# A change to a kernel

A Trainium2 kernel in raw Bass. Each change is traced through the code before it is run; then its result is given, and at the end why.

## The inputs

From the reference program:

~~~python
D_MODEL = 2048
BATCH = 1
SEQ = 1024
DEPTH = 1
D_MIX = D_MODEL
HEAD_DIM = 64
RWKV_WIDTH = D_MIX // 2
RWKV_HEADS = RWKV_WIDTH // HEAD_DIM
DECAY_LORA = 64
ICLR_LORA = 64
ATTN_WIDTH = D_MIX - RWKV_WIDTH
ATTN_Q_HEADS = ATTN_WIDTH // HEAD_DIM
GQA_GROUP = 8
ATTN_KV_HEADS = ATTN_Q_HEADS // GQA_GROUP
KV_WIDTH = ATTN_KV_HEADS * HEAD_DIM
WINDOW = 128
BLOCK = 128
RMS_EPS = 1e-5
LNX_EPS = 64e-5
NEG_INF = -1e30
RWKV_COLS = 4 * RWKV_WIDTH + DECAY_LORA + ICLR_LORA
ATTN_COLS = 2 * ATTN_WIDTH + 2 * KV_WIDTH
IN_COLS = RWKV_COLS + ATTN_COLS
kernel_name = "hymba_rwkv7_swa_sink_alibi_block"
_drawn_inputs = setup_inputs
def setup_inputs(seed: int = 0) -> dict:
    key = jax.random.key(seed)
    ks = jax.random.split(key, 20)
    f32 = jnp.float32
    L = DEPTH
    x = jax.random.normal(ks[0], (BATCH, SEQ, D_MODEL), f32)
    norm_gain = 1.0 + 0.05 * jax.random.normal(ks[1], (L, D_MODEL), f32)
    w_in = jax.random.normal(ks[2], (L, D_MODEL, IN_COLS), f32) * D_MODEL ** -0.5
    mu_rwkv = jax.random.uniform(ks[3], (L, RWKV_COLS), f32)
    w0 = jax.random.uniform(ks[4], (L, RWKV_WIDTH), f32, minval=-4.0, maxval=1.0)
    w_up = jax.random.normal(ks[5], (L, DECAY_LORA, RWKV_WIDTH), f32) * 0.5 * DECAY_LORA ** -0.5
    a0 = 0.5 * jax.random.normal(ks[6], (L, RWKV_WIDTH), f32)
    a_up = jax.random.normal(ks[7], (L, ICLR_LORA, RWKV_WIDTH), f32) * 0.5 * ICLR_LORA ** -0.5
    k_k = 0.85 + 0.05 * jax.random.normal(ks[8], (L, RWKV_WIDTH), f32)
    k_a = 1.0 + 0.05 * jax.random.normal(ks[9], (L, RWKV_WIDTH), f32)
    r_k = -0.04 + 0.02 * jax.random.normal(ks[10], (L, RWKV_HEADS, HEAD_DIM), f32)
    lnx_gain = 1.0 + 0.05 * jax.random.normal(ks[11], (L, RWKV_WIDTH), f32)
    lnx_bias = 0.01 * jax.random.normal(ks[12], (L, RWKV_WIDTH), f32)
    attn_sinks = 0.5 * jax.random.normal(ks[13], (L, ATTN_Q_HEADS), f32)
    w_out = jax.random.normal(ks[14], (L, D_MIX, D_MODEL), f32) * D_MIX ** -0.5
    final_gain = 1.0 + 0.05 * jax.random.normal(ks[15], (D_MODEL,), f32)
    return {"x": x, "norm_gain": norm_gain, "w_in": w_in, "mu_rwkv": mu_rwkv, "w0": w0,
            "w_up": w_up, "a0": a0, "a_up": a_up, "k_k": k_k, "k_a": k_a, "r_k": r_k,
            "lnx_gain": lnx_gain, "lnx_bias": lnx_bias, "attn_sinks": attn_sinks,
            "w_out": w_out, "final_gain": final_gain}
def setup_inputs(seed=0):
    import zlib
    import numpy as np
    out = dict(_drawn_inputs(seed))
    spreads = {}
    factors = {'w_up': 4.345,
     'k_k': 32.098,
     'k_a': 3.496,
     'r_k': 4.218,
     'lnx_gain': 3.563,
     'lnx_bias': 26.272,
     'attn_sinks': 6.888}
    for name, (base, spread) in spreads.items():
        noise = np.random.default_rng([zlib.crc32(name.encode()), seed]).standard_normal(out[name].shape)
        drawn = base * np.exp(spread * noise) if base else spread * noise
        out[name] = __import__('jax').numpy.asarray(drawn.astype(out[name].dtype))
    for name, factor in factors.items():
        out[name] = (out[name] * factor).astype(out[name].dtype)
    return out
~~~

## The kernel

This version passes the check below. Parts that the changes do not touch are left out, as marked.

~~~python
import math
from contextlib import ExitStack
import concourse.bass as bass
import numpy as np
from concourse import mybir
F32 = mybir.dt.float32
F32R = mybir.dt.float32r
U8 = mybir.dt.uint8
ALU = mybir.AluOpType
ACT = mybir.ActivationFunctionType
AX = mybir.AxisListType.X
P = 128
T = 1024
D = 2048
KC = D // P
HD = 64
PAIRS = 8
HEADS = 2 * PAIRS
LORA = 64
# ... lines 20 to 24 left out
C = 64
BT = 128
SUB = 32
SETS = 4
OWN = SUB // SETS
HALF = T // 2
SB = BT // 2
KEYS = BT + SB
NB = HALF // BT
NCH = HALF // C
BH = 2 * NB
# ... lines 36 to 42 left out
INTERVALS = 2 * PAIRS
# ... lines 44 to 49 left out
RAW, SPLIT, STAGE, SECOND = 3, 5, 5, 3
# ... lines 51 to 62 left out
def constants():
# ... lines 64 to 66 left out
    t["ident"] = (r == c)
    t["same_head"] = (r // HD == c // HD)
    t["mean"] = np.full((128, 128), 1.0 / D)
    s, u = r % C, np.arange(C)[None, :]
    t["amask"] = np.concatenate([s <= u, s < u, s < u, s <= u], axis=1)
    key = np.arange(KEYS)[None, :]
    d = BT + r % SB - key
    t["dist"] = np.where((d >= 0) & (d < BT), d, 1e33)
    t["dist0"] = np.where((d >= 0) & (d < BT) & (key + r - r % SB >= BT), d, 1e33)
# ... lines 76 to 88 left out
def quarter_at(gq):
    s, part_ = divmod(gq, 4)
    for first in IN_TURN:
        if first <= s < first + 2:
            part_, second = divmod(gq - 4 * first, 2)
            return first + second, part_
# ... lines 95 to 100 stand in the diff
    return slice(0, C) if c == 0 else slice(C, 2 * C)
def head_rows(hh):
    return slice(hh * HD, (hh + 1) * HD)
TURNS = ((0, 0), (1, 1), (0, 1), (1, 0))
def many(ap, n):
    return ap.unsqueeze(1).broadcast_to([ap.shape[0], n, ap.shape[1]])
def program(nc, io, scr):
    with ExitStack() as ctx:
# ... lines 109 to 124 left out
        own_stage = [sb(f"stage{i}", [P, HALF]) for i in range(3)]
# ... lines 126 to 128 left out
        decay = sb("decay", [P, NCH, C + 1])
# ... lines 130 to 143 left out
        qr = sb("qr", [P, NB, 4, C])
        v = sb("v", [P, HALF])
        q = sb("q", [P, HALF])
        sa = sb("sa", [P, HALF])
        gs = sb("gs", [P, HALF])
        bs = sb("bs", [P, HALF])
        kw = sb("kw", [P, 2, BT + T])
        va = sb("va", [P, 1 + T // BT, P])
        vs = sb("vs", [P, NB + 2, HD])
# ... lines 153 to 156 left out
        kkt, kkt_r = with_rounded("kkt", [P, BH, C])
# ... lines 158 to 160 left out
        xt = sb("xt", [P, BH, C])
        ym = sb("ym", [P, BH, C])
        zs, zs_r = with_rounded("zs", [P, BH, C])
        wr, wr_r = with_rounded("wr", [P, BH, C])
        score = sb("score", [P, 4, 2 * BT])
        pt = sb("pt", [P, 2, HALF])
        state = sb("state", [P, PAIRS, HD])
        states = sb("states", [P, NCH + 1, HD])
        sub_ident = sb("sub_ident", [P, SUB * OWN])
        y = ym[:].rearrange("p (b h) d -> p b h d", h=2)
        ysq = zs
        hs = wr[:].rearrange("p (b h) d -> p b h d", h=2)
        score_at = score[:].rearrange("p x t -> p (x t)")[:, 0:4 * KEYS]
# ... lines 174 to 179 stand in the diff
        sq = [a, s1]
        stage = [[own_stage[0][:], own_stage[1][:], own_stage[2][:], k, sw]] * 3
        kw_f = kw[:].rearrange("p v t -> p (v t)")
        stage.append([own_stage[0][:], own_stage[1][:], own_stage[2][:], kw_f[:, 0:HALF], kw_f[:, HALF:2 * HALF]])
        second = [late[:, i] for i in range(SECOND)]
        second_sq = [score[:, 0:2].rearrange("p f t -> p (f t)"), score[:, 2:4].rearrange("p f t -> p (f t)")]
        sq_sum = pt[:, 0]
# ... lines 187 to 189 left out
        flat = [z[:].rearrange("p b t -> p (b t)") for z in (xt, ym, zs, wr, kkt)]
# ... lines 191 to 193 left out
        xn = [[work[:, i] for i in range(8)] + [late[:, i] for i in range(8)],
              flat + [q[:], sa[:], gs[:], bs[:], score_f[:, 0], score_f[:, 1],
                      pt[:, 0], pt[:, 1]]]
        psum = ctx.enter_context(nc.psum_tensor("psum", [P, 8, HALF], F32))
# ... lines 198 to 201 left out
        x_landed = [sem(f"x_landed{i}") for i in range(STAGE)]
# ... lines 203 to 206 left out
        x_high, x_ready, x_squared, sq_used = sem("x_high"), sem("x_ready"), sem("x_squared"), sem("sq_used")
# ... lines 208 to 213 left out
        k_ready, squares, norm_done, inv_ready = sem("k_ready"), sem("squares"), sem("norm_done"), sem("inv_ready")
# ... lines 215 to 220 left out
        t_full, t_read, kkt_full, kkt_read = sem("t_full"), sem("t_read"), sem("kkt_full"), sem("kkt_read")
# ... lines 222 to 224 left out
        s_full, s_read, negmax = sem("s_full"), sem("s_read"), sem("negmax")
        p_ready, p_norm = sem("p_ready"), sem("p_norm")
        pt_full, pt_read = sem("pt_full"), sem("pt_read")
        o_full, mixa_ready, mixa_stored = sem("o_full"), sem("mixa_ready"), sem("mixa_stored")
# ... lines 229 to 246 left out
        def const(name):
            return cst[:, slice(*CONSTS[name])]
# ... lines 249 to 251 left out
        def current(gq):
            return [(j, gq - base(j)) for j in range(INTERVALS + 1) if 0 <= gq - base(j) < TAIL]
        def chunk_group(gq):
            for ph in range(1, 4):
                group, odd = divmod(gq - (4 * FIRST[ph] - 6), 2)
                if 0 <= group < 4 and not odd:
                    return ph, group
            return None
        with nc.Block() as block:
            @block.sync
            def _(sp):
# ... lines 263 to 268 left out
                def load_x(ph, c):
                    x = 16 * ph + c
                    if x >= STAGE:
                        sp.wait_ge(x_ready, x - STAGE + 1)
                    if ph == 0 and c >= STAGE:
# ... lines 274 to 279 stand in the diff
                    if ph < 2:
                        src = io["x_t"][c, :, cols]
                    else:
                        if c < PAIRS:
                            sp.wait_ge(mix_stored, 16 * (PAIRS * (ph - 2) + c + 1))
                        else:
                            sp.wait_ge(mixa_stored, 16 * (PAIRS * (ph - 2) + c - PAIRS + 1))
                        src = scr["MIX"][c, :, cols]
                    sp.dma_start(stage[ph][x % STAGE], src).then_inc(x_landed[x % STAGE], 16)
# ... lines 289 to 296 left out
                def recurrence(i, at):
                    if at == 2:
                        sp.wait_ge(a_read, 2 * i + 2)
                        blocks = scr["L"].rearrange("(x c m s t) -> x c s m t", x=2, c=2, s=SUB, t=SUB)
                        for x in range(2):
                            for c in range(2):
                                first = us_rows(c).start + SUB * x
                                sp.dma_start(blocks[x, c],
                                             am[first:first + SUB, :, :, c, 1 - c, SUB * x:SUB * (x + 1)].rearrange(
# ... lines 306 to 312 left out
                    if at == 12:
                        sp.wait_ge(inv_done, i + 1)
                        sp.dma_start(scr["X"].rearrange("(p f) -> p f", p=HD), sub_io[0:HD, 0]).then_inc(x_out, 16)
                        sp.wait_ge(sub_done, i + 1)
                        rows = scr["XT"].rearrange("(p j q s) -> q p j s", j=OWN, q=SETS, s=SUB)
                        for q_ in range(SETS):
                            sp.dma_start(rows[q_], sub_xt[q_::SETS]).then_inc(xt_out, 16)
                        sp.wait_ge(x_out, 16 * (i + 1))
                        columns = scr["X"].rearrange("(c m s j) -> c s m j", c=2, s=SUB, j=OWN)
                        for c in range(2):
                            first = us_rows(c).start
                            sp.dma_start(sub_io[first:first + SUB, 0].rearrange("s (m j) -> s m j", j=OWN), columns[c]
                                         ).then_inc(x_back, 16)
                    if at == 13:
                        sp.wait_ge(xt_out, SETS * 16 * (i + 1))
                        sp.wait_ge(u_full, 2 * i)
                        rows = scr["XT"].rearrange("(x m h t s) -> x h t m s", x=2, h=2, t=SUB, s=SUB)
                        for hh in range(2):
                            for x in range(2):
                                first = HD * hh + SUB * x
                                sp.dma_start(xt[first:first + SUB, :, SUB * x:SUB * (x + 1)], rows[x, hh]
                                             ).then_inc(xt_back, 16)
# ... lines 335 to 341 stand in the diff
                        sp.dma_start(scr["MIX"][n, :, cols], ym[:].rearrange("p m t -> p (m t)")
                                     ).then_inc(mix_stored, 16)
                def residual(u):
                    if u >= 2:
                        sp.wait_ge(tile_read, OUT0 + u - 1)
                    else:
                        sp.wait_ge(rkr_ready, INTERVALS)
                        sp.wait_ge(lora_done, 2 * INTERVALS)
                        sp.wait_ge(exps, INTERVALS)
                    h, t = divmod(u, KC)
# ... lines 352 to 403 left out
            def _(pool):
                count = [0]
                def then(ins):
                    ins.then_inc(pool_steps, 1)
                    count[0] += 1
                    pool.wait_ge(pool_steps, count[0])
                def inverses(i):
# ... lines 411 to 417 left out
                    for s in range(SUB - 1):
# ... lines 419 to 423 left out
                        rows = sub_x[:, s + 1:, 0:width]
# ... lines 425 to 433 left out
                def accumulate(u):
                    pool.wait_ge(c_squared, u + 1)
                    if u % KC == 0:
                        pool.wait_ge(t_full, 3 * INTERVALS)
                        pool.wait_ge(bonus_read, INTERVALS)
# ... lines 439 to 461 left out
            def _(act):
                def copy(dst, src, scale=1.0):
                    return nc.scalar.activation(dst, src, ACT.Copy, scale=scale)
                def high(gq):
# ... lines 466 to 468 left out
                    copy(w_hi[gq % SPLIT][:], w_raw[gq % RAW][:]).then_inc(w_high, 1)
                def slices(ph, group):
                    if ph:
                        act.wait_ge(w_used, 4 * (FIRST[ph] - 2) + 2 * group + 2)
                    for c in range(4 * group, 4 * group + 4):
                        x = 16 * ph + c
                        act.wait_ge(x_landed[x % STAGE], 16 * (x // STAGE + 1))
                        scale = par1[:, c:c + 1] if ph < 2 else 1.0
                        copy(x_hi[:, c], stage[ph][x % STAGE], scale).then_inc(x_high, 1)
                        if ph == 0:
                            if c >= 2:
                                act.wait_ge(sq_used, c - 1)
                            nc.scalar.activation(sq[c % 2], stage[0][x % STAGE], ACT.Square).then_inc(x_squared, 1)
# ... lines 482 to 504 left out
                def channels(j, at):
# ... lines 506 to 514 left out
                    if at == 3:
                        act.wait_ge(summed, j + 1)
                        nc.scalar.activation(decay[:, :, 1:C + 1], sw.rearrange("p (c t) -> p c t", t=C),
# ... lines 518 to 525 left out
                    if at == (20 if last_of_half(j) else 22):
                        act.wait_ge(rkr_ready, j + 1)
                        copy(zs_r[:], s1).then_inc(rkr_high, 1)
# ... lines 529 to 534 left out
                def exponentials(i, rnd):
                    act.wait_ge(negmax, 2 * i + rnd + 1)
                    for x in range(4):
                        nc.scalar.activation(prob[:, x], prob[:, x], ACT.Exp, bias=top[:, 1, x:x + 1],
                                             accum_out=top[:, 2, x:x + 1])
# ... lines 540 to 548 stand in the diff
                        for m in range(2):
                            act.wait_ge(t_full, 3 * i + m + 1)
                            copy(late[:, 4 + m], psum[:, 6 + m]).then_inc(t_read, 1)
                        act.wait_ge(t_full, 3 * i + 3)
                        for c in range(2):
                            ins = copy(late[vs_rows(c), 6 + c], psum[vs_rows(c), 2])
                        ins.then_inc(t_read, 1)
                    if at == 6:
                        for c in range(2):
                            act.wait_ge(z_full, i + 1)
                            ins = copy(zs[:, NB * c:NB * (c + 1)].rearrange("p b d -> p (b d)"),
                                       psum[:, 2 + c, 0:NB * C], -1.0)
                        ins.then_inc(z_read, 1)
                    if at == 7:
# ... lines 563 to 576 stand in the diff
                    if at == 25:
                        act.wait_ge(y_centred, i + 1)
                        if i < INTERVALS - 1:
                            act.wait_ge(bonus_done, i + 2)
                        nc.scalar.activation(ysq[:], ym[:], ACT.Square).then_inc(y_squared, 1)
                    if at == 27:
                        act.wait_ge(y_var, i + 1)
                        nc.scalar.activation(stat[:, 1], stat[:, 1], ACT.Sqrt, bias=eps[:, 1:2], scale=1.0 / HD
                                             ).then_inc(y_root, 1)
                def values_by_chunk(i):
                    act.wait_ge(u_full, 2 * i + 1)
                    for c, hh in TURNS:
                        us = us_rows(c)
                        ins = copy(uv[us, c, :, hh], psum[us, 4 + hh, 0:NB * C].rearrange("p (b d) -> p b d", b=NB))
                    ins.then_inc(u_read, 1)
                def chain(i, m):
                    act.wait_ge(state_full, NCH * i + m + 1)
                    dst = states[:, m + 1] if m < NCH - 1 else state[:, i % PAIRS]
                    copy(dst, psum[:, 6, m * HD:(m + 1) * HD], pc[:, i % 2, m:m + 1]).then_inc(state_new, 1)
                def square(u):
                    h, t = divmod(u, KC)
# ... lines 598 to 643 left out
            def _(dve):
                count = [0]
                def then(ins):
                    ins.then_inc(steps, 1)
                    count[0] += 1
                    dve.wait_ge(steps, count[0])
                def low(gq):
# ... lines 651 to 653 left out
                def slices(ph, group):
                    for c in range(4 * group, 4 * group + 4):
# ... lines 656 to 658 left out
                        if ph < 2:
                            ins = nc.vector.scalar_tensor_tensor(x_lo[:, c], src, par1[:, c:c + 1], hi,
                                                                 ALU.mult, ALU.subtract)
                        else:
                            ins = nc.vector.tensor_tensor(x_lo[:, c], src, hi, ALU.subtract)
                        ins.then_inc(x_ready, 1)
# ... lines 665 to 684 left out
                def prepare(gq):
# ... lines 686 to 706 left out
                    if at == 8:
# ... lines 708 to 710 left out
                        cols = slice(BT + h * HALF, BT + (h + 1) * HALF)
# ... lines 712 to 720 left out
                def channels(j, at):
# ... lines 722 to 732 left out
                    if at == 7:
                        dve.wait_ge(exps, j + 1)
                        nc.vector.tensor_copy(pc[:, j % 2], decay[:, :, C])
                        dve.wait_ge(sigma_a, j + 1)
                        dve.wait_ge(t_full, 3 * j)
                        then(nc.vector.scalar_tensor_tensor(sw, k, p(n, "k_k"), a, ALU.mult, ALU.mult))
                        then(nc.vector.tensor_tensor(
                            kb[:, :, 1:3].rearrange("p b s t -> p b (s t)"), sw.rearrange("p (b t) -> p b t", b=NB),
                            grow.rearrange("p (b t) -> p b t", b=NB), ALU.mult))
                    if at == 8:
                        then(nc.vector.tensor_scalar(a, a, 1.0, p(n, "k_a"), ALU.subtract, ALU.mult))
                        then(nc.vector.scalar_tensor_tensor(a, a, 1.0, k, ALU.add, ALU.mult))
                        then(nc.vector.tensor_tensor(kb[:, :, 0:4:3], a.rearrange(chunks, b=NB, c=2),
                                                     grow.rearrange(chunks, b=NB, c=2), ALU.mult))
# ... lines 747 to 750 left out
                    if at == 12:
                        dve.wait_ge(s_full, 2 * j)
                        read_tile(tile_of(j, Q_T), q[:], HD ** -0.5)
# ... lines 754 to 756 left out
                        dve.sem_inc(squares_split, 1)
                    if at == 14:
                        dve.wait_ge(norm_done, j + 1)
                        then(nc.vector.tensor_scalar(grow, psum[:, 3], 1e-24, None, ALU.max))
                        dve.sem_inc(inv_ready, 1)
# ... lines 762 to 768 stand in the diff
                                qr[:, :, 2 - c], k.rearrange(chunks, b=NB, c=2)[:, :, c],
                                decay[:, :, 0:C].rearrange("p (b c) t -> p b c t", c=2)[:, :, c], ALU.mult)
                        then(ins)
                        dve.sem_inc(kk_read, 1)
                    if at == (23 if last_of_half(j) else 16):
                        read_tile(tile_of(j, GA_T), g)
                        dve.sem_inc(ga_ready, 1)
                    if at == (25 if last_of_half(j) else 22):
                        dve.wait_ge(ga_sig, j + 1)
                        dve.wait_ge(mixa_stored, 16 * j)
                        then(nc.vector.tensor_tensor(sa[:], g, sig, ALU.mult))
# ... lines 780 to 789 left out
                    if at == (19 if last_of_half(j) else 21):
                        then(nc.vector.tensor_tensor(
                            qr[:, :, 0:4:3], r.rearrange(chunks, b=NB, c=2),
                            decay[:, :, 1:C + 1].rearrange("p (b c) t -> p b c t", c=2), ALU.mult))
                        then(nc.vector.scalar_tensor_tensor(s1, r, p(n, "r_k"), a, ALU.mult, ALU.mult))
                        dve.sem_inc(rkr_ready, 1)
                    if at == 24:
                        dve.wait_ge(bonus_done, j + 1)
                        then(nc.vector.tensor_tensor(r, v[:], psum[:, 3], ALU.mult))
# ... lines 799 to 808 left out
                def masked(i, half):
                    dve.wait_ge(a_full, 2 * i + half + 1)
                    for hh in range(2):
                        bank = (6, 4)[half] + hh
                        ins = nc.vector.tensor_tensor(
# ... lines 814 to 817 left out
                def softmax_scores(i, rnd):
                    h, n = divmod(i, PAIRS)
                    dve.wait_ge(s_full, 2 * i + rnd + 1)
                    if rnd:
                        dve.wait_ge(pt_full, 2 * i + 1)
                    for hh in range(2):
                        slope = 2.0 ** (-8.0 * (2 * n + hh + 1) / HEADS)
                        for bb in range(2):
                            dist = const("dist0" if h == 0 and rnd == 0 and bb == 0 else "dist")
                            ins = nc.vector.scalar_tensor_tensor(
                                prob[:, 2 * bb + hh], dist, -slope, psum[:, (6, 4)[rnd] + hh,
                                                              bb * KEYS:(bb + 1) * KEYS],
                                ALU.mult, ALU.add)
                    then(ins)
                    dve.sem_inc(s_read, 1)
                def softmax_top(i, rnd):
# ... lines 834 to 837 left out
                    then(nc.vector.scalar_tensor_tensor(top[:, 1].rearrange(pairs, h=2),
                                                        top[:, 0].rearrange(pairs, h=2), -1.0, sink,
                                                        ALU.mult, ALU.min))
# ... lines 841 to 843 left out
                def softmax_norm(i, rnd):
                    dve.wait_ge(p_ready, 2 * i + rnd + 1)
                    then(nc.vector.tensor_tensor(part[:], top[:, 2], top[:, 3], ALU.add))
                    then(nc.vector.reciprocal(part[:], part[:]))
                    for x in range(4):
                        ins = nc.vector.tensor_scalar(prob[:, x], prob[:, x], part[:, x:x + 1], None, ALU.mult)
                    then(ins)
                    dve.sem_inc(p_norm, 1)
                def between_blocks(i):
                    h, n = divmod(i, PAIRS)
                    kv = slice((n // 4) * HD, (n // 4 + 1) * HD)
# ... lines 855 to 869 stand in the diff
                    if lev == 0:
                        dve.wait_ge(mix_stored, 16 * i)
                    for x in range(2):
                        part_ = psum[:, 4 + x, 0:NB * SUB].rearrange("p (b t) -> p b t", b=NB)
                        if lev == 0:
                            ins = nc.vector.tensor_copy(ym[:, NB * x:NB * (x + 1), 0:SUB], part_)
                        else:
                            for c in range(2):
                                first = us_rows(c).start
                                ins = nc.vector.tensor_scalar(xt[HD * x:HD * x + SUB, NB * c:NB * (c + 1), SUB:],
                                                              part_[first:first + SUB], -1.0, None, ALU.mult)
                    then(ins)
                    dve.sem_inc(lev_read, 1)
                def keys_by_chunk(i):
                    dve.wait_ge(u_full, 2 * i + 2)
                    for hh in range(2):
                        ins = nc.vector.tensor_copy(wr[:, hh::2],
                                                    psum[:, 6 + hh, 0:NB * C].rearrange("p (b d) -> p b d", b=NB))
                    then(ins)
                    dve.sem_inc(wr_read, 1)
                def transition(i):
                    dve.wait_ge(mg_full, i + 1)
                    dve.wait_ge(mt_zero, i + 1)
                    for c in range(2):
                        for hh in range(2):
                            rows = slice(hh * HD, (hh + 1) * HD)
                            ins = nc.vector.tensor_tensor(
                                mt[rows, c::2, rows], many(const("ident")[rows, rows], NB),
                                psum[rows, 4 + c, 0:NB * HD].rearrange("p (b t) -> p b t", b=NB), ALU.subtract)
                    then(ins)
                    dve.sem_inc(mt_ready, 1)
                    for c in range(2):
                        ins = nc.vector.tensor_tensor(
                            gt[:, :, c], qr[:, :, 3 * c],
                            psum[:, 4 + c, NB * HD:2 * NB * HD].rearrange("p (b t) -> p b t", b=NB), ALU.subtract)
                    then(ins)
                    dve.sem_inc(gt_ready, 1)
                def centre(i):
                    spread = [P, BH, HD]
                    then(nc.vector.tensor_reduce(stat[:, 0], ym[:], AX, ALU.add))
                    then(nc.vector.tensor_scalar(stat[:, 0], stat[:, 0], -1.0 / HD, None, ALU.mult))
                    then(nc.vector.tensor_tensor(ym[:], ym[:], stat[:, 0].unsqueeze(2).broadcast_to(spread),
                                                 ALU.add))
                    dve.sem_inc(y_centred, 1)
                def recurrence(i, at):
                    if at == 5:
                        softmax_scores(i, 0)
                    if at == 6:
                        softmax_top(i, 0)
                    if at == 9:
# ... lines 920 to 934 stand in the diff
                        dve.wait_ge(y_full, i + 1)
                        dve.wait_ge(h_read, i + 1)
                        for hh in range(2):
                            ins = nc.vector.tensor_tensor(
                                y[:, :, hh], psum[:, 4 + hh, 0:NB * HD].rearrange("p (b d) -> p b d", b=NB),
                                hs[:, :, hh], ALU.add)
                        then(ins)
                        dve.sem_inc(y_read, 1)
                    if at == 26:
                        dve.wait_ge(y_squared, i + 1)
                        then(nc.vector.tensor_reduce(stat[:, 1], ysq[:], AX, ALU.add))
                        dve.sem_inc(y_var, 1)
                    if at == 27:
                        spread = [P, BH, HD]
                        dve.wait_ge(y_root, i + 1)
                        then(nc.vector.reciprocal(stat[:, 1], stat[:, 1]))
                        then(nc.vector.tensor_tensor(ym[:], ym[:], stat[:, 1].unsqueeze(2).broadcast_to(spread),
                                                     ALU.mult))
                        dve.sem_inc(y_norm, 1)
                    if at == 33:
                        dve.wait_ge(yt_full, i + 1)
                        mix = ym[:].rearrange("p m t -> p (m t)")
                        then(nc.vector.tensor_tensor(mix, psum[:, 2], gs[:], ALU.mult))
                        dve.sem_inc(yt_read, 1)
                        then(nc.vector.tensor_tensor(mix, mix, bs[:], ALU.add))
                        dve.sem_inc(mix_ready, 1)
                def add(u):
                    h, t = divmod(u, KC)
                    dve.wait_ge(w_used, done(OUT0 + u))
                    dve.wait_ge(xin_landed[u % 2], 16 * (u // 2 + 1))
                    if u == KC:
                        dve.wait_ge(mix_stored, 16 * INTERVALS)
                    nc.vector.tensor_tensor(xn[h][t], psum[:, (OUT0 + u) % 2], x_in[u % 2], ALU.add
                                            ).then_inc(tile_read, 1)
# ... lines 969 to 1039 left out
            def _(pe):
                def turn(dst, src):
                    return nc.tensor.transpose(dst, src, const("ident"))
                def quarter(gq, between):
# ... lines 1044 to 1047 left out
                    for kk in range(QK):
                        c = QK * part_ + kk
                        if s in FIRST:
                            pe.wait_ge(x_ready, 16 * FIRST.index(s) + c + 1)
                        if kk == 2:
                            between()
                        cols = slice(kk * P, (kk + 1) * P)
                        for wt, xx in ((w_hi, x_hi), (w_hi, x_lo), (w_lo, x_hi)):
                            mm = nc.tensor.matmul(psum[:, s % 2], wt[gq % SPLIT][:, cols], xx[:, c],
# ... lines 1057 to 1060 left out
                        if s == 0:
# ... lines 1062 to 1064 left out
                            nc.tensor.matmul(psum[:, 2], const("mean"), sq[c % 2], start=(c == 0), stop=(c == KC - 1)
                                             ).then_inc(sq_used, 1)
                def channels(j, at):
                    if at == 1:
                        h = j // PAIRS
                        pe.wait_ge(up_landed[j % 2], 16 * (j // 2 + 1))
                        pe.wait_ge(lora_ready, 2 * h + 2)
                        pe.wait_ge(rooted, h + 1)
# ... lines 1073 to 1079 stand in the diff
                            rows = slice(x * LORA, (x + 1) * LORA)
                            nc.tensor.matmul(psum[:, 2 + x], lora_up[j % 2][rows, :], lora[rows, :],
                                             start=True, stop=True).then_inc(lora_done, 1)
                    if at == 4 and j % PAIRS == 0:
                        h = j // PAIRS
                        pe.wait_ge(va_raw, h + 1)
                        pe.wait_ge(sigma_a, j + 1)
                        for b in range(NB):
                            mm = turn(psum[:, 3, b * P:(b + 1) * P], raw[:, 1 + b * P:1 + (b + 1) * P])
                        mm.then_inc(va_full, 1)
                    if at == 9:
# ... lines 1091 to 1096 left out
                        nc.tensor.matmul(psum[:, 3], heads_r[:], wr_r[:], start=False, stop=True
                                         ).then_inc(norm_done, 1)
# ... lines 1099 to 1104 left out
                def products(i, half):
# ... lines 1106 to 1111 left out
                    for bb in range(2):
                        b = 2 * half + bb
                        for c in range(2):
                            for hh in range(2):
                                rows = slice(hh * HD, (hh + 1) * HD)
                                dst = psum[:, (6, 4)[half] + hh, (2 * bb + c) * P:(2 * bb + c + 1) * P]
                                mm = nc.tensor.matmul(
                                    dst.rearrange("p (x t) -> p x t", t=C),
                                    kb[rows, b, 2 * c:2 * c + 2].rearrange("p s t -> p (s t)"),
                                    qr[rows, b, c::2], start=True, stop=True)
                    mm.then_inc(a_full, 1)
                def turns(i):
                    pe.wait_ge(a_read, 2 * i + 2)
                    if i < INTERVALS - 1:
                        pe.wait_ge(sigma_w, i + 2)
                    for m in range(2):
                        for f in range(4):
                            b, c = 2 * m + f // 2, f % 2
                            mm = turn(psum[:, 6 + m, f * P:(f + 1) * P],
                                      kb[:, b, 2 * c:2 * c + 2].rearrange("p s t -> p (s t)"))
                        mm.then_inc(t_full, 1)
# ... lines 1133 to 1147 stand in the diff
                        pe.wait_ge(t_read, 3 * i + 2)
                    for bb in range(2):
                        b = 2 * rnd + bb
                        for sub, hh in TURNS:
                            rows, first = head_rows(hh), b * BT + sub * SB
                            mm = nc.tensor.matmul(psum[sub * SB:(sub + 1) * SB, (6, 4)[rnd] + hh,
                                                       bb * KEYS:(bb + 1) * KEYS],
                                                  q[rows, first:first + SB],
                                                  kw[rows, n // 4, h * HALF + first:h * HALF + first + KEYS],
                                                  start=True, stop=True, skip_group_check=True)
                    mm.then_inc(s_full, 1)
# ... lines 1159 to 1197 stand in the diff
                        for c, hh in TURNS:
                            mm = nc.tensor.matmul(psum[head_rows(hh), bank + c, b * C:(b + 1) * C], lhs(b, c, hh),
                                                  rhs(b, c, hh), start=True, stop=True, skip_group_check=True)
                    return mm
                def from_heads(bank, lhs, rhs):
                    for b in range(NB):
                        for c, hh in TURNS:
                            rows, m = head_rows(hh), NB * c + b
                            mm = nc.tensor.matmul(psum[us_rows(c), bank + hh, b * C:(b + 1) * C], lhs[rows, m],
                                                  rhs[rows, m], start=True, stop=True, skip_group_check=True)
                    return mm
                def under(i):
                    for b in range(NB):
                        for c, hh in TURNS:
                            us, out = us_rows(c).start, HD * hh + SUB
                            mm = nc.tensor.matmul(
# ... lines 1214 to 1216 left out
                                start=True, stop=True, skip_group_check=True)
                    mm.then_inc(lev_full, 1)
                def corner(i):
                    for b in range(NB):
                        for c, hh in TURNS:
                            rows, out, m = slice(HD * hh + SUB, HD * (hh + 1)), us_rows(c).start, NB * c + b
                            mm = nc.tensor.matmul(psum[out:out + SUB, 4 + hh, b * SUB:(b + 1) * SUB],
                                                  ym[rows, m, 0:SUB], xt[rows, m, SUB:],
                                                  start=True, stop=True, skip_group_check=True)
                    mm.then_inc(lev_full, 1)
                def recurrence(i, at):
# ... lines 1228 to 1232 left out
                    if at == 5:
                        scores(i, 0)
                        scores(i, 1)
                        pe.wait_ge(t_read, 3 * i + 3)
                        if i == PAIRS - 1:
                            pe.wait_ge(va_read, 2)
                        mm = from_chunks(2, lambda b, c, hh: am[vs_rows(c), b, hh, c, 1 - c],
                                         lambda b, c, hh: uv[vs_rows(c), c, b, hh])
# ... lines 1241 to 1256 stand in the diff
                    if at == 17:
                        pe.wait_ge(lev_read, 2 * i + 1)
                        pe.wait_ge(xt_back, 4 * 16 * (i + 1))
# ... lines 1260 to 1265 stand in the diff
                        pe.wait_ge(u_read, i + 1)
                        pe.wait_ge(wr_read, i + 1)
                        for b in range(NB):
                            for hh in range(2):
                                rows = slice(hh * HD, (hh + 1) * HD)
                                for c in range(2):
                                    us = us_rows(c)
                                    nc.tensor.matmul(psum[rows, 4 + c, b * HD:(b + 1) * HD], wr[us, 2 * b + hh],
                                                     kbt[us, b, c, rows], start=True, stop=True,
                                                     skip_group_check=True)
                                    mm = nc.tensor.matmul(
                                        psum[rows, 4 + c, (NB + b) * HD:(NB + b + 1) * HD], wr[us, 2 * b + hh],
                                        am[us, b, hh, c, c], start=True, stop=True, skip_group_check=True)
                        mm.then_inc(mg_full, 1)
                        for b in range(NB):
                            for c in range(2):
                                for hh in range(2):
                                    rows = slice(hh * HD, (hh + 1) * HD)
                                    mm = nc.tensor.matmul(psum[rows, 6, (2 * b + c) * HD:(2 * b + c + 1) * HD],
                                                          kbt[:, b, c, rows], uv[:, c, b, hh],
                                                          start=(b == 0 and c == 0), stop=False,
                                                          skip_group_check=True)
                        for b in range(NB):
                            for hh in range(2):
                                for c in range(2):
                                    mm = nc.tensor.matmul(psum[vs_rows(c), 7, (2 * b + hh) * HD:(2 * b + hh + 1) * HD],
                                                          am[:, b, hh, c, c], uv[:, c, b, hh],
                                                          start=True, stop=True, skip_group_check=True)
# ... lines 1294 to 1296 left out
                    if at == 24:
                        pe.wait_ge(gt_ready, i + 1)
                        for b in range(NB):
                            for c in range(2):
                                for hh in range(2):
                                    rows = slice(hh * HD, (hh + 1) * HD)
# ... lines 1303 to 1313 left out
                def chain(i, m):
# ... lines 1315 to 1318 left out
                    nc.tensor.matmul(psum[:, 6, m * HD:(m + 1) * HD], mt[:, m], states[:, m], start=False, stop=True,
                                     skip_group_check=True).then_inc(state_full, 1)
                for gq in range(QUARTERS):
# ... lines 1322 to 1326 left out
                    if gq == 31:
                        pe.wait_ge(sq_added, KC)
                        nc.tensor.matmul(psum[:, 4], const("mean"), sq_sum, start=True, stop=True).then_inc(ms_done, 1)
# ... lines 1330 to 1387 left out
def kernel(**inputs):
# ... lines 1389 to 1394 left out
    scr = {name: nc.dram_tensor(f"scratch_{name}", shape, F32).ap() for name, shape in SCRATCH.items()}
# ... lines 1396 to 1399 left out
~~~

## The check

Each version is built for the chip and then run in the instruction-level simulator with its race detector on. The run must end, and the outputs must be finite and agree with the reference within bounds. A version can fail by a data race, a semaphore race, a deadlock, NaN or inf, wrong values, a read of memory that it has not written, or a refusal by the build. The simulator fills memory that was never written with NaN and refuses most reads of bytes that still belong to an earlier tile.

## Change 1, to the kernel above

~~~diff
--- before.py
+++ after.py
@@ -95,6 +95,10 @@
     return s, part_
 def done(s):
     return 4 * s + (7 if s in IN_TURN else 4)
+def values_before(ph):
+    return (0, PAIRS - 1, INTERVALS - 1, INTERVALS)[ph]
+def slices_before(i):
+    return 1 + (i >= values_before(1)) + (i >= values_before(2))
 def us_rows(c):
     return slice(C, 2 * C) if c == 0 else slice(0, C)
 def vs_rows(c):
@@ -174,6 +178,8 @@
         prob = score_at.rearrange("p (x t) -> p x t", t=KEYS)
         mt = score[:].rearrange("p f (m k) -> p (f m) k", m=2)
         gt = pt[:, 0].rearrange("p (b c t) -> p b c t", b=NB, c=2)
+        turned = [[own_stage[0][:, 0:2 * KEYS], own_stage[1][:, 0:2 * KEYS]],
+                  [pt[:, 0, 0:2 * KEYS], pt[:, 1, 0:2 * KEYS]]]
         sub_x = sub_io[:, 0].rearrange("p (s j) -> p s j", j=OWN)
         sub_xt = sub_io[:, 1].rearrange("p (j s) -> p j s", s=SUB)
         x32 = sub_io[:, 0].rearrange("p (m t) -> p m t", t=SUB)
@@ -274,6 +280,8 @@
                         sp.wait_ge(x_squared, c - STAGE + 1)
                     if ph in (1, 2) and x % STAGE >= 3:
                         sp.wait_ge(kk_read, PAIRS * ph)
+                    if ph and x % STAGE < 3:
+                        sp.wait_ge(o_full, values_before(ph))
                     if ph == 3:
                         sp.wait_ge(s_full, 2 * INTERVALS)
                     cols = slice((ph % 2) * HALF, (ph % 2 + 1) * HALF)
@@ -335,7 +343,7 @@
                     h, n = divmod(i, PAIRS)
                     cols = slice(h * HALF, (h + 1) * HALF)
                     if at == 20:
-                        sp.wait_ge(mixa_ready, 2 * i + 2)
+                        sp.wait_ge(mixa_ready, i + 1)
                         sp.dma_start(scr["MIX"][PAIRS + n, :, cols], sa[:]).then_inc(mixa_stored, 16)
                     if at == 35:
                         sp.wait_ge(mix_ready, i + 1)
@@ -540,9 +548,20 @@
                     nc.scalar.activation(top[:, 3], part[:], ACT.Exp).then_inc(p_ready, 1)
                 def turned_p(i, rnd):
                     act.wait_ge(pt_full, 2 * i + rnd + 1)
-                    act.wait_ge(o_full, 2 * i + rnd)
-                    copy(pt[:, 0, 0:2 * KEYS], psum[:, 6, 0:2 * KEYS])
-                    copy(pt[:, 1, 0:2 * KEYS], psum[:, 7, 0:2 * KEYS]).then_inc(pt_read, 1)
+                    if rnd == 0:
+                        act.wait_ge(o_full, i)
+                        act.wait_ge(x_ready, KC * slices_before(i))
+                    copy(turned[rnd][0], psum[:, 6, 0:2 * KEYS])
+                    copy(turned[rnd][1], psum[:, 7, 0:2 * KEYS]).then_inc(pt_read, 1)
+                def turned_kk(i, rnd):
+                    act.wait_ge(kkt_full, 2 * i + rnd + 1)
+                    if i < INTERVALS - 1:
+                        act.wait_ge(norm_done, i + 2)
+                    for c, hh in TURNS:
+                        m = NB * c + 2 * rnd
+                        ins = copy(kkt[head_rows(hh), m:m + 2],
+                                   psum[us_rows(c), 6:8, 2 * KEYS + hh * HD:2 * KEYS + (hh + 1) * HD])
+                    ins.then_inc(kkt_read, 1)
                 def recurrence(i, at):
                     if at == 3:
                         act.wait_ge(t_full, 3 * i + 1)
@@ -563,14 +582,12 @@
                         exponentials(i, 0)
                     if at == 9:
                         turned_p(i, 0)
+                        turned_kk(i, 0)
                     if at == 11:
-                        act.wait_ge(kkt_full, i + 1)
-                        if i < INTERVALS - 1:
-                            act.wait_ge(norm_done, i + 2)
-                        copy(kkt[:].rearrange("p m d -> p (m d)"), psum[:, 7]).then_inc(kkt_read, 1)
                         exponentials(i, 1)
                     if at == 14:
                         turned_p(i, 1)
+                        turned_kk(i, 1)
                     if at == 19:
                         act.wait_ge(h_full, i + 1)
                         copy(wr[:].rearrange("p m d -> p (m d)"), psum[:, 7]).then_inc(h_read, 1)
@@ -762,7 +779,7 @@
                     if at == (14 if last_of_half(j) else 19):
                         then(nc.vector.reciprocal(grow, grow))
                     if at == (16 if last_of_half(j) else 20):
-                        dve.wait_ge(kkt_full, j)
+                        dve.wait_ge(kkt_full, 2 * j)
                         then(nc.vector.scalar_tensor_tensor(k, k, p(n, "k_k"), grow, ALU.mult, ALU.mult))
                         for c in range(2):
                             ins = nc.vector.tensor_tensor(
@@ -855,15 +872,14 @@
                     if n == 0:
                         dve.wait_ge(va_read, h + 1)
                         dve.wait_ge(pool_inited, 1)
-                    dve.wait_ge(o_full, 2 * i)
+                    dve.wait_ge(o_full, i)
                     skip = 1 - h
                     nc.vector.tensor_copy(vs[0:SB, 1 + skip:NB + 2], va[SB:BT, NB * h + skip:NB * (h + 1) + 1, kv])
                     then(nc.vector.tensor_copy(vs[SB:BT, skip:NB + 1], va[0:SB, NB * h + skip:NB * (h + 1) + 1, kv]))
                     dve.sem_inc(vs_ready, 1)
-                def attended(i, rnd):
-                    dve.wait_ge(o_full, 2 * i + rnd + 1)
-                    cols = slice(rnd * 2 * BT, (rnd + 1) * 2 * BT)
-                    then(nc.vector.tensor_tensor(sa[:, cols], sa[:, cols], psum[:, (6, 2)[rnd], 0:2 * BT], ALU.mult))
+                def attended(i):
+                    dve.wait_ge(o_full, i + 1)
+                    then(nc.vector.tensor_tensor(sa[:], sa[:], psum[:, 2], ALU.mult))
                     dve.sem_inc(mixa_ready, 1)
                 def level(i, lev):
                     dve.wait_ge(lev_full, 2 * i + lev + 1)
@@ -920,15 +936,13 @@
                         softmax_scores(i, 1)
                     if at == 10:
                         softmax_top(i, 1)
-                    if at == 11:
-                        attended(i, 0)
                     if at == 12:
                         softmax_norm(i, 1)
                     if at == 17:
                         level(i, 1)
                         then(nc.vector.tensor_copy(states[:, 0], state[:, i % PAIRS]))
                     if at == 18:
-                        attended(i, 1)
+                        attended(i)
                     if at == 19:
                         transition(i)
                     if at == 24:
@@ -1073,7 +1087,7 @@
                         pe.wait_ge(inv_ready, j)
                         pe.wait_ge(bonus_read, j)
                         if j >= 2:
-                            pe.wait_ge(mixa_ready, 2 * (j - 1))
+                            pe.wait_ge(mixa_ready, j - 1)
                         if j >= 3:
                             pe.wait_ge(yt_read, PAIRS - 1 if j == PAIRS else j - 2)
                         for x in range(2):
@@ -1133,15 +1147,6 @@
                     for b in range(NB):
                         mm = turn(psum[:, 2, b * P:(b + 1) * P], v[:, b * P:(b + 1) * P])
                     mm.then_inc(t_full, 1)
-                def turn_kk(i):
-                    for m in range(BH):
-                        c, b = divmod(m, NB)
-                        for hh in range(2):
-                            rows = head_rows(hh)
-                            mm = nc.tensor.matmul(psum[rows, 7, m * C:(m + 1) * C], qr[rows, b, 2 - c],
-                                                  const("ident")[rows, rows], start=True, stop=True,
-                                                  skip_group_check=True)
-                    mm.then_inc(kkt_full, 1)
                 def scores(i, rnd):
                     h, n = divmod(i, PAIRS)
                     if rnd == 0:
@@ -1159,39 +1164,42 @@
                 def turn_p(i, rnd):
                     pe.wait_ge(p_norm, 2 * i + rnd + 1)
                     if rnd:
-                        pe.wait_ge(mixa_ready, 2 * i + 1)
-                        pe.wait_ge(kkt_read, i + 1)
+                        pe.wait_ge(pt_read, 2 * i + 1)
+                        pe.wait_ge(kkt_read, 2 * i + 1)
                     for bb in range(2):
                         for f in range(3):
                             mm = turn(psum[:, 6 + bb, f * P:(f + 1) * P],
                                       score_at[:, bb * 2 * KEYS + f * P:bb * 2 * KEYS + (f + 1) * P])
                     mm.then_inc(pt_full, 1)
-                def values(i, rnd):
+                    for bb in range(2):
+                        mm = turn(psum[:, 6 + bb, 3 * P:4 * P],
+                                  qr[:, 2 * rnd + bb, 1:3].rearrange("p s t -> p (s t)"))
+                    mm.then_inc(kkt_full, 1)
+                def values(i):
                     h, n = divmod(i, PAIRS)
                     kv = slice((n // 4) * HD, (n // 4 + 1) * HD)
-                    pe.wait_ge(pt_read, 2 * i + rnd + 1)
+                    pe.wait_ge(pt_read, 2 * i + 2)
                     pe.wait_ge(vs_ready, i // 4 + 1)
-                    def add(bb, sub, hh, keys, f, first, last):
+                    def add(b, sub, hh, keys, f, first, last):
                         nonlocal mm
-                        at = bb * BT + sub * SB
-                        mm = nc.tensor.matmul(psum[head_rows(hh), (6, 2)[rnd], at:at + SB], keys,
-                                              pt[keys_rows[f][hh], bb, f * P + sub * SB:f * P + (sub + 1) * SB],
+                        at = b * BT + sub * SB
+                        mm = nc.tensor.matmul(psum[head_rows(hh), 2, at:at + SB], keys,
+                                              turned[b // 2][b % 2][keys_rows[f][hh],
+                                                                    f * P + sub * SB:f * P + (sub + 1) * SB],
                                               start=first, stop=last, skip_group_check=True)
                     mm = None
                     every, low, high = slice(0, BT), slice(0, SB), slice(SB, BT)
                     keys_rows = ((every, None), (low, high), (None, every))
-                    for bb in range(2):
-                        b = 2 * rnd + bb
+                    for b in range(NB):
                         own = NB * h + b + 1
                         for sub in range(2):
-                            add(bb, sub, 0, vs[:, b + 1] if sub else va[:, own - 1, kv], 0, bb + sub == 0, False)
-                            add(bb, sub, 1, va[:, own, kv] if sub else vs[:, b + 1], 2, bb + sub == 0, False)
-                    for bb in range(2):
-                        b = 2 * rnd + bb
+                            add(b, sub, 0, vs[:, b + 1] if sub else va[:, own - 1, kv], 0, b + sub == 0, False)
+                            add(b, sub, 1, va[:, own, kv] if sub else vs[:, b + 1], 2, b + sub == 0, False)
+                    for b in range(NB):
                         own = NB * h + b + 1
                         for sub in range(2):
-                            add(bb, sub, 0, vs[low, b + 2] if sub else va[low, own, kv], 1, False, True)
-                            add(bb, sub, 1, va[high, own - 1, kv] if sub else vs[high, b], 1, False, True)
+                            add(b, sub, 0, vs[low, b + 2] if sub else va[low, own, kv], 1, False, True)
+                            add(b, sub, 1, va[high, own - 1, kv] if sub else vs[high, b], 1, False, True)
                     mm.then_inc(o_full, 1)
                 def from_chunks(bank, lhs, rhs):
                     for b in range(NB):
@@ -1241,16 +1249,13 @@
                         mm.then_inc(z_full, 1)
                     if at == 9:
                         turn_p(i, 0)
-                    if at == 11:
-                        values(i, 0)
-                        turn_kk(i)
                     if at == 14:
                         turn_p(i, 1)
                     if at == 16:
                         if i:
                             pe.wait_ge(yt_read, i)
                         pe.wait_ge(z_read, i + 1)
-                        values(i, 1)
+                        values(i)
                         pe.wait_ge(s_read, 2 * i + 2)
                         pe.wait_ge(x_back, 2 * 16 * (i + 1))
                         under(i)
@@ -1260,6 +1265,7 @@
                         corner(i)
                     if at == 18:
                         pe.wait_ge(lev_read, 2 * i + 2)
+                        pe.wait_ge(kkt_read, 2 * i + 2)
                         from_heads(4, xt, zs).then_inc(u_full, 1)
                         from_heads(6, xt, kkt).then_inc(u_full, 1)
                     if at == 19:
~~~

### Trace

1. The diff, hunk by hunk.
 - New `values_before` = (0, 7, 15, 16) and `slices_before`.
 - New `turned`: round 0 in `own_stage[0..1][:, 0:384]`, round 1 in `pt`.
 - `load_x` gains a wait on `o_full` for stage slots 0 to 2.
 - SP at 20: the `mixa_ready` count becomes i + 1.
 - ACT `turned_p`: new destinations, with `o_full` and `x_ready` waits in round 0 only. New `turned_kk` copies banks 6 and 7, columns 384:512, into `kkt`. The whole-bank-7 copy at 11 goes.
 - DVE: `kkt_full` wait becomes 2j, `between_blocks` waits `o_full` i, and `attended` runs once over all of `sa` and bank 2.
 - PE: `mixa_ready` j - 1; `turn_kk` removed; `turn_p` also transposes `qr` into banks 6 and 7; `values` runs once into bank 2; a `kkt_read` wait is added at 18.

2. Sizes. `KEYS = BT + SB` = 128 + 64 = 192, so 2*KEYS = 384 = 3*P. `score_at` has 768 columns, and bb = 1, f = 2 ends at 384 + 384 = 768. A bank holds 512 fp32: P takes 0:384 and the kk transpose 384:512. Everything fits, and `own_stage` rows of 512 columns hold 384.

3. Does the phase guard on `own_stage` cover both directions? For i = 0 to 6, `turned_p(i, 0)` waits `x_ready` 16: phase 0 is consumed. Phase 1 loads into slots 0 to 2 wait `o_full` 7, so values(0..6) are done. For i = 7, ACT waits `x_ready` 32, and phase 2 loads wait `o_full` 15. For i = 15 the counts are 48, and phase 3 waits 16. Each writer waits for the other's last reader. ACT itself reads the phase 0 slices for the squares before it reaches `turned_p`, whose `pt_full` wait follows PE's `x_squared` waits, and `x_ready` follows `x_high`. The alternation closes as a data question.

4. Can it lock up? The loads of slots 3 and 4 already wait `kk_read` 8 or 16, which DVE reaches at 16 of channels 7 or 15. Those channels run beside recurrence 6 or 14: channel j waits `t_full` 3*j, set by interval j - 1. values(6) at 16 raises `o_full` to 7 at the same place. The SP issue order and `base` are among the omitted lines, so no cycle can be shown from the printed ones.

5. Counts. `o_full` now rises once per interval: `between_blocks` i, `turned_p` i, `attended` i + 1. `mixa_ready` rises once: SP i + 1, and PE j - 1 at channel j means attended(j - 2) is done. That is the former 2*(j - 1). `kkt_full` and `kkt_read` rise twice per interval: DVE 2j, `turn_p(i, 1)` 2i + 1, PE at 18 2i + 2. All agree.

6. Does `turned_kk` put the right values in `kkt`? The transpose input is `qr[:, b, 1:3]`, partitions (head, d), columns (s, t). Its output has rows (s, t) and columns (head, d). DVE puts chunk c in `qr[:, :, 2 - c]`, so c = 0 is s = 1, rows 64:128, which is `us_rows(0)`. Columns 384 + hh*64 are head hh. With m = NB*c + 2*rnd, two blocks come from banks 6 and 7. The layout equals what the removed matmuls gave. Source and destination shapes are both [64, 2, 64].

7. Does overwriting `kkt` at 9, instead of 11, meet an earlier reader? `turned_kk` keeps the `norm_done` i + 2 wait. PE issues the old `from_heads(6, xt, kkt)` before that increment, and MATMULs complete in program order per the Trainium skill's TensorE page. The producer lines of `norm_done` are partly omitted, so whether waiting for it two steps earlier can lock ACT stays undecided; DVE's printed work at 9 needs only `s_full` and `pt_full`.

8. `values(i)` over all of bank 2: the first matmul per head half (b + sub = 0) has `start`, the others land on disjoint columns with cleared bits, and the second group adds. Keys for b come from `turned[b // 2][b % 2]`, so b = 2 reads `pt[:, 0]`. `pt_read` 2i + 2 covers both rounds since ACT's copies are in FIFO order. Bank 2's previous content was read: `z_read` i + 1 and, for i > 0, `yt_read` i are awaited. The merged pass is numerically sound.

9. Now the new instructions in `turn_p`. The order on PE is: six transposes into banks 6 and 7, columns 0:384; `mm.then_inc(pt_full, 1)` on the sixth; then two transposes into `psum[:, 6 + bb, 3 * P:4 * P]`; then `kkt_full`. ACT's `turned_p` starts from `act.wait_ge(pt_full, 2 * i + rnd + 1)` and reads `psum[:, 6, 0:2 * KEYS]`, then `psum[:, 7, 0:2 * KEYS]`. Does anything hold ACT until the kk transposes finish? For i = 0, round 0: `pt_full` reaches 1 after the sixth transpose; the other waits are `o_full` 0 and `x_ready` 16, neither of which follows the seventh. The `kkt_full` 1 wait stands only in `turned_kk`, after both copies. Does anything hold PE? Between the sixth and seventh transposes there is no wait. `pt_read` is awaited only at round 1.

10. So PE writes bank 6, columns 384:512, all 128 partitions, while ACT may read bank 6, columns 0:384, all 128 partitions, and likewise bank 7. The bytes are disjoint but bank and quadrants are the same. The Trainium skill's PSUM page states that TensorE writing and ScalarE reading one bank and quadrant at once raises `PSUM_COLLISION`, disjoint columns included, and that guarding must be by bank and quadrant. Round 1 repeats it: `turned_p(i, 1)` waits only `pt_full` 2i + 2. The unchanged code separates such pairs by bank: `turns` increments per bank 6 + m, and `copy(late[:, 4 + m], psum[:, 6 + m])` reads a bank already finished.

11. Could the removed code have had the same overlap? `turn_kk` wrote bank 7 at 11, after `values(i, 0)` awaited `pt_read` 2i + 1 on the same PE queue, so ACT's reads of banks 6 and 7 were complete. That ordering went with the move into `turn_p`.

12. Weighing. Data layout, counts and stage guards close. The lock-up questions at SP and `norm_done` are open only through omitted lines. The unordered PE write against ACT read of banks 6 and 7 is present in every interval and both rounds, from the first trip on. The forecast is a race by PSUM bank conflict; what remains in doubt is whether the detector counts disjoint columns of one bank.

Verdict before the run: it fails with a data race (chance of passing: 24 in 100).

### Result

The version failed with a data race.

~~~text
PsumBankConflict: PSUM bank conflict (core 0): Activation READ(psum) and the earlier PE WRITE(psum) both use PSUM bank 6, partitions 0-31, and nothing orders them: the earlier instruction is PE instruction #636 and engine Activation is only synchronized with PE instructions through #635.
Prior Instruction I-13758 :  PE Matmult out=[dt.float32@psum_set+3456:[[4096, 128], [1, 128]]] in=[dt.float32@cst_set:[[1024, 128], [1, 128]], dt.float32@qr_set+64:[[1024, 128], [1, 128]]] start_tensor_calc=True stop_tensor_calc=True is_transpose=True tile_size=(128, 128) tile_position=(0, 0) 
Current Instruction I-4690 : ACT Activation wait:S[x_ready]>=16 out=[dt.float32@stage0_set:[[512, 128], [1, 384]]] in=[dt.float32@psum_set+3072:[[4096, 128], [1, 384]], 0, 1, 0] func=ActivationFunctionType.Copy 
~~~

## Trying a fix

Steps 9 and 10 found it. PE #636 is the first `qr_set+64` transpose, at 3456 = 6*512 + 384; `pt_full` carries ACT only through #635, while I-4690 reads from 3072. Issuing both kk transposes before the P transposes makes the existing `pt_full` cover banks 6 and 7, in both rounds.

~~~diff
--- before.py
+++ after.py
@@ -1168,12 +1168,12 @@
                         pe.wait_ge(kkt_read, 2 * i + 1)
                     for bb in range(2):
+                        mm = turn(psum[:, 6 + bb, 3 * P:4 * P],
+                                  qr[:, 2 * rnd + bb, 1:3].rearrange("p s t -> p (s t)"))
+                    mm.then_inc(kkt_full, 1)
+                    for bb in range(2):
                         for f in range(3):
                             mm = turn(psum[:, 6 + bb, f * P:(f + 1) * P],
                                       score_at[:, bb * 2 * KEYS + f * P:bb * 2 * KEYS + (f + 1) * P])
                     mm.then_inc(pt_full, 1)
-                    for bb in range(2):
-                        mm = turn(psum[:, 6 + bb, 3 * P:4 * P],
-                                  qr[:, 2 * rnd + bb, 1:3].rearrange("p s t -> p (s t)"))
-                    mm.then_inc(kkt_full, 1)
                 def values(i):
                     h, n = divmod(i, PAIRS)
~~~

All eight transposes now precede `pt_full`, which ACT awaits before reading either bank. Counts are unchanged, `turned_kk` still follows `turned_p`, and round 1 still awaits both reads, so no new bank overlap appears. `kkt_full` still follows the last read of `qr`. The remaining risk is a fault hidden by the first stop: a lock-up over the earlier `norm_done` wait or the stage loads, whose order is partly left out. Chance of passing: 80 in 100.

The patched version passed the check.

The patched version passed in the simulator; it was not run on a chip. This confirms the order for banks 6 and 7; round 1 was not tested apart from round 0. The patch cures the fault and keeps the merged `values` pass. The `qr` transposes can no longer run beside ACT's copies, which was the conflict itself. A wait for `kkt_full` at `2 * i + rnd + 1` in `turned_p` was another place. The sentence "`kkt_full` still follows the last read of `qr`" is too wide: `transition` reads slots 0 and 3 of `qr` later, on DVE itself. It holds for the printed reads of slots 1 and 2, which are the slots that DVE rewrites behind its `kkt_full` wait.

## Why change 1 failed

The Trainium skill's PSUM page gives the deciding rule: guard PSUM by bank and quadrant, not by address. An increment does not cover what is issued after it on its queue, so a write issued after it to the same bank and quadrant needs an order of its own against the reader it releases. Before the change, the `pt_read` wait in `values(i, 0)` stood ahead of `turn_kk` on PE.

A chip could be harmed where the two accesses overlap in time: the PSUM page reports an error status and wrong data for readers whose accesses collide, disjoint columns included (this kernel on a chip: not run).

The trace in hindsight. The forecast of a race was right. Step 9 decided it, and step 10 supplied the bank-and-quadrant rule.

One sentence is too wide. Step 9 says "`pt_read` is awaited only at round 1"; `values` also awaits it, at `2 * i + 2`. That wait comes later and orders nothing here. Step 8 misnames an operand: `turned[b // 2][b % 2]` holds the transposed probabilities, while the argument `keys` comes from `va` and `vs`. The indexing it derives is right.

Step 3 ("`x_ready` follows `x_high`"), step 4 ("run beside recurrence 6 or 14") and step 7 (the old `kkt` reader before `norm_done`) lean on left-out lines. The result settles step 12's doubt: the detector counts disjoint columns of one bank. The patched version keeps the stage guards and the `norm_done` wait and ends, so the lock-up doubts of steps 4 and 7 did not materialise there in the simulator. Round 1's overlap was not reported separately.

To carry over. When a change appends TensorE writes after the increment that releases a reader, check whether they touch the PSUM banks that reader uses; where they do, disjoint columns of the same bank and quadrant are not enough, and something must order the two accesses.
